# Transformer block with attention, pooling and shared plus routed experts

A Trainium2 kernel in raw Bass, and a series of changes to it. Each change is traced through the code, then its result is given.

After attention, pooling and routing, the kernel walks blocks of 128 token rows through a shared expert and the routed experts. The sync engine loads expert weights into two slots of `RAW`; the scalar engine copies each piece into the high half of `WS`, and a subtraction writes the residual into the low half, so that `parts` forms each product from three matmuls for each `k`. In each of up to 272 blocks the tensor engine runs a gate/up product into `B[7]`, transposes the next rows, runs a down product into `B[4]` and `B[5]` from the `hh` and `hl` that the preceding block left, and transposes `hb` into `B[6]`. GpSimd gathers rows ahead into `xg` and scatters `ys` into `acc_tab` with an add. Counting semaphores such as `y_done`, `hT_a`, `hT_sb` and `y_v`, each compared in the loop with `b` plus 1 or 2, order the engines.

## The inputs

The reference program's inputs, by name, type and shape:

~~~text
x: float32 [1, 2048, 1024]
c: float32 [1, 1024]
positions: int32 [1, 2048]
ada_w: float32 [1, 1024, 6144]
ada_b: float32 [1, 6144]
norm1_g: float32 [1, 1024]
w_in: float32 [1, 1024, 1280]
attn_sinks: float32 [1, 8]
pool_w: float32 [1, 4, 128, 128]
pool_scale: float32 [1, 512]
w_out: float32 [1, 1024, 1024]
norm2_g: float32 [1, 1024]
w_router: float32 [1, 1024, 128]
router_bias: float32 [1, 128]
w_gate_e: float32 [1, 128, 1024, 256]
w_up_e: float32 [1, 128, 1024, 256]
w_down_e: float32 [1, 128, 256, 1024]
w_sh_gate: float32 [1, 1024, 256]
w_sh_up: float32 [1, 1024, 256]
w_sh_down: float32 [1, 256, 1024]
final_g: float32 [1024]
~~~

## The kernel

This version passes the check below. Parts that the changes do not touch are left out, as marked.

~~~python
import concourse.bass as bass
from concourse import mybir
from contextlib import ExitStack
import numpy as np
P = 128
T = 2048
D = 1024
KD = D // P
NT = T // P
HD = 64
NH = 8
QW = NH * HD
KVW = 2 * HD
PW = 512
NPG = 4
POOL_WINDOWS = (2, 4, 8, 16)
IN = QW + 2 * KVW + PW
ROT = 16
E = 128
F = 256
TOPK = 8
NG = 8
GE = E // NG
TOPG = 4
ROUTED_SCALE = 2.5
EPS = 1e-6
PAD = T
EW = 6144
SLOTS = 2
UNROLL = 8
AHEAD = 4
ACT_PER_TILE = 7
DVE_PER_TILE = 43
TAB = 3 * P
NTABS = 10
GUW = 4096
PIECE = 1024
NEG = -1e30
COLS = dict(ident=P, band0=NPG * P, band=NPG * P, bandp=NPG * P, tri=P, cum=P, iota=P, base=P,
            blk=3, after=3, start=3, shrec=2 * NT, k128=16, inv=ROT, iotag=NG, tok=NT)
AT = {}
# ... lines 42 to 45 left out
NCONST = _n
def constants():
    c = np.zeros((P, NCONST), np.float32)
    def put(name, a):
        at, w = AT[name]
        c[:, at:at + w] = np.broadcast_to(a, (P, w))
    s, t = np.arange(P)[:, None], np.arange(P)[None, :]
    put("ident", np.eye(P))
    eye = np.eye(P)
    first, cur, prev = [], [], []
# ... lines 56 to 81 left out
    def __init__(self, eng, sem):
        self.eng, self.sem, self.base, self.n = eng, sem, 0, 0
    def link(self, ins):
        ins.then_inc(self.sem, 1)
        self.n += 1
        self.wait()
    def mark(self, ins):
        ins.then_inc(self.sem, 1)
        self.n += 1
    def wait(self):
        self.eng.wait_ge(self.sem, self.base + self.n)
def build(nc, A, out):
    f32, i32, u32, bf16 = mybir.dt.float32, mybir.dt.int32, mybir.dt.uint32, mybir.dt.bfloat16
    ALU, ACT, AX = mybir.AluOpType, mybir.ActivationFunctionType, mybir.AxisListType
    ctx = ExitStack()
    ctx.enter_context(nc.allow_non_contiguous_dma(reason="a few small vectors, columns of 4 bytes"))
    with ctx:
        def sb(name, shape, dt=f32):
            return ctx.enter_context(nc.sbuf_tensor(name, shape, dt))
        def sem(name):
            return ctx.enter_context(nc.semaphore(name))
        h2_tab = nc.dram_tensor("h2_tab", [T + P, D], f32).ap()
        acc_tab = nc.dram_tensor("acc_tab", [T + P, D], f32).ap()
        rec_tab = nc.dram_tensor("rec_tab", [(E + 1) * T, 2], i32).ap()
        row_tab = nc.dram_tensor("row_tab", [NTABS * P], i32).ap()
        cst = sb("cst", [P, NCONST])
        def C(name):
            at, w = AT[name]
            return cst[:, at:at + w]
        ident = C("ident")
        f32r = mybir.dt.float32r
        arena = sb("arena", [P, 48000])
        arena_at = nc.sbuf_base - 4 * 48000
        W = arena[:, 0:25600]
# ... lines 116 to 127 left out
        S = arena[:, 25600:42880]
        cut = [0]
        def take(*shape):
            n = int(np.prod(shape))
            a = S[:, cut[0]:cut[0] + n]
            cut[0] += n
            if len(shape) == 2:
                a = a.rearrange("p (a b) -> p a b", a=shape[0])
            return a
# ... lines 137 to 152 left out
        PT = take(NH, P)
# ... lines 154 to 169 left out
        NSTRIP = 3
# ... lines 171 to 176 left out
        smallc = sb("smallc", [P, 256])
        col = lambda n, w=1: smallc[:, n:n + w]
        ssq1, v1, l1, y1, t1, r1 = (col(n) for n in range(6))
        ssq2, v2, l2, y2, t2, r2 = (col(n) for n in range(6, 12))
# ... lines 181 to 192 left out
        offi = sb("offi", [P, NTABS], i32)
        tab = cst[0:1, AT["band0"][0]:AT["band0"][0] + (NTABS + 1) * P].bitcast(i32)
        nblk_i = sb("nblk_i", [1, 2], i32)
        rec = sb("rec", [P, UNROLL, 2], i32)
        recf = rec[:, :, :].bitcast(f32)
        PB = ctx.enter_context(nc.psum_tensor("PB", [P, 8, 512], f32))
        B = [PB[:, n, :] for n in range(8)]
        names = """c_wt c_cst c_pos c_ada0 c_ada1 c_ada2 c_win c_small c_vec c_rest settled z_pool z_fill z_rec z_dve
            p_mod p_xT p_sc p_rk p_proj p_bd p_h2T p_PT p_rt p_pv p_py p_qkT p_wo
            a_c a_trig a_xT a_exp a_qk a_u a_h2T a_PT a_rt a_v a_aT a_qkT a_sq1 a_y1 a_sq2 a_y2 a_ch
            v_c v_cb v_mod v_trig v_wo v_x1 v_sub v_v1 v_v2 v_h2 v_P v_rank v_recs v_rope v_mx v_PT v_yT v_mask v_xn v_ch v_c16
            s_xin s_xres st_x1 st_h2 st_rec
            e_cnt e_nb e_cum e_off e_tab e_row e_thr
            w_gu w_dn a_hig a_hid v_spg v_spd rec_ld xg_r0 xg_r1 xg_r2 xg_r3 xg_used gu_done eg_done h_ready hT_a hT_sb xgT_a xgT_v y_done y_v added
            f_in0 f_in1 f_in2 f_in3 f_in4 f_sq f_v f_ln f_y f_out f_st f_g f_go f_ch""".split()
        s = {n: sem(n) for n in names}
        def W8(eng, name, val):
            if isinstance(val, int) and val <= 0:
                return
            eng.wait_ge(s[name], val)
        def settle(eng):
            eng.sem_inc(s["settled"], 1)
        def ok(j):
            return not isinstance(j, int) or 0 <= j < NT
        def tiles(eng, step, chain=None, per_tile=0):
            for i in range(-2, 2):
                step(i)
            if chain:
                n0 = chain.n
            with eng.Fori(2, 14) as i:
                if chain:
                    chain.base, chain.n = eng.snap(i * per_tile + (n0 - 2 * per_tile)), 0
                step(i)
                if chain:
# ... lines 227 to 231 left out
        def rows(table, i):
            return table[bass.ds(i * P, P), :]
        def over(name, width, at, dt=f32):
            return nc.alloc_sbuf_tensor_at(name, [P, width], dt, offset=arena_at + 4 * at)
        RAW = over("RAW", SLOTS * EW, 0)
        WS = over("WS", 2 * SLOTS * EW, SLOTS * EW, f32r)
        WSf = WS[:, :].bitcast(f32)
        xg = [arena[:, 36864 + n * D:36864 + (n + 1) * D] for n in range(AHEAD)]
        XR = over("XR", 2 * D, 40960, f32r)
# ... lines 241 to 243 left out
        HR = over("HR", 512, 45056, f32r)
        hh, hl = (HR[:, n * F:(n + 1) * F].rearrange("p (k n) -> p k n", k=2) for n in range(2))
        hhf = HR[:, 0:F].bitcast(f32).rearrange("p (k n) -> p k n", k=2)
        hb = arena[:, 45568:45824]
        eg = arena[:, 45824:46080]
        FG = arena[:, 46080:47104]
# ... lines 250 to 255 left out
        def _(sp):
# ... lines 257 to 261 left out
            def strip(m):
                n = m % NSTRIP
                sp.dma_start(ada[n], ada_w[:, :, 512 * m:512 * (m + 1)]).then_inc(s[f"c_ada{n}"], 16)
                sp.dma_start(adab[n], A["ada_b"][0:1, 512 * m:512 * (m + 1)].to_broadcast([P, 512])).then_inc(s[f"c_ada{n}"], 16)
# ... lines 266 to 294 left out
            def step(i):
                if ok(i + 2) and not (isinstance(i, int) and i == -2):
                    W8(sp, "v_xn", i + 2)
                    sp.dma_start(xin, rows(A["x"][0], i + 2)).then_inc(s["s_xin"], 16)
# ... lines 299 to 308 left out
            def load(m, slot, part):
                at = slot * EW
                if isinstance(m, int) and m == 0:
                    src = lambda name: A[{"gate": "w_sh_gate", "up": "w_sh_up", "down": "w_sh_down"}[name]][0].rearrange("(k p) n -> p k n", p=P)
                else:
                    e = sp.value_load(tab[0:1, bass.ds(m + (9 * P - 1), 1)] if not isinstance(m, int) else tab[0:1, 9 * P + m - 1:9 * P + m],
                                      min_val=0, max_val=E - 1)
                    src = lambda name: A[f"w_{name}_e"][0, bass.ds(e, 1)].rearrange("a (k p) n -> p (a k) n", p=P)
                if part == "gu":
                    guv = RAW[:, at:at + GUW].rearrange("p (k a n) -> p k a n", k=KD, a=2)
                    sp.dma_start(guv[:, :, 0, :], src("gate")).then_inc(s["w_gu"], 16)
                    sp.dma_start(guv[:, :, 1, :], src("up")).then_inc(s["w_gu"], 16)
                else:
                    sp.dma_start(RAW[:, at + GUW:at + EW].rearrange("p (k n) -> p k n", k=2),
                                 src("down")).then_inc(s["w_dn"], 16)
            sp.wait_ge(s["p_proj"], NT)
            load(0, 0, "gu")
# ... lines 326 to 328 left out
            sp.wait_ge(s["e_row"], 16)
            sp.dma_start(tab[:, 0:NTABS * P], row_tab.rearrange("(a n) -> a n", a=1)).then_inc(s["e_tab"], 16)
            sp.wait_ge(s["e_tab"], 16)
            sp.wait_ge(s["p_wo"], NT)
            nload = sp.value_load(nblk_i[0:1, 1:2], min_val=TOPK + 1, max_val=E + 1)
            sp.wait_ge(s["w_gu"], 32)
            load(1, 1, "gu")
            sp.wait_ge(s["w_dn"], 16)
            load(1, 1, "dn")
            with sp.Fori(1, E // SLOTS + 1) as q:
                for n in range(SLOTS):
                    m = sp.snap(q * SLOTS + n)
                    with sp.If(m < nload):
                        sp.wait_ge(s["w_gu"], m * 32)
                        settle(sp)
                        sp.wait_ge(s["v_spg"], m - 1)
                        settle(sp)
                        load(m, n, "gu")
                        sp.wait_ge(s["w_dn"], m * 16)
                        settle(sp)
                        sp.wait_ge(s["v_spd"], m - 1)
                        settle(sp)
                        load(m, n, "dn")
            sp.wait_ge(s["w_gu"], nload * 32)
            settle(sp)
            sp.wait_ge(s["w_dn"], nload * 16)
            settle(sp)
            sp.dma_start(FG, A["final_g"].rearrange("(a n) -> a n", a=1).to_broadcast([P, D])).then_inc(s["f_g"], 16)
            sp.wait_ge(s["f_go"], 1)
            for n, (lo, hi) in enumerate(groups):
                sp.dma_start(fa[:, lo:hi, :], acc_tab[lo * P:hi * P, :].rearrange("(t p) n -> p t n", p=P)).then_inc(s[f"f_in{n}"], 16)
            for t in range(NT):
                sp.wait_ge(s["f_out"], t + 1)
# ... lines 362 to 364 left out
        def _(g):
# ... lines 366 to 371 left out
            for n in range(2):
                at = T + n * (P // 2)
                g.dma_start(acc_tab[at:at + P // 2, :], zeros[0:P // 2, :]).then_inc(s["added"], 16)
            def step(i):
                if ok(i - 2):
                    W8(g, "v_recs", i - 1)
                    settle(g)
                    for j in range(TOPK):
                        g.indirect_dma_start(rec_tab, bass.IndirectOffsetOnAxis(ap=posi[:, j:j + 1], axis=0),
                                             recs[:, j, :].bitcast(i32), None).then_inc(s["st_rec"], 16)
            g.wait_ge(s["z_fill"], 48)
# ... lines 383 to 388 left out
            g.wait_ge(s["st_x1"], 16 * NT)
            nblk = g.value_load(nblk_i[0:1, 0:1], min_val=NT + 1, max_val=NT + 255)
            def load_rec(b, slot):
                off = g.value_load(tab[0:1, bass.ds(b + 1, 1)] if not isinstance(b, int) else tab[0:1, b + 1:b + 2],
                                   min_val=0, max_val=(E + 1) * T - P)
                g.dma_start(rec[:, slot, :], rec_tab[bass.ds(off, P), :]).then_inc(s["rec_ld"], 16)
            def gather(n):
                settle(g)
                g.indirect_dma_start(xg[n % AHEAD], None, h2_tab,
                                     bass.IndirectOffsetOnAxis(ap=rec[:, n % UNROLL, 0:1], axis=0)).then_inc(s[f"xg_r{n % AHEAD}"], 16)
            for n in range(AHEAD + 2):
                load_rec(n, n)
            g.wait_ge(s["rec_ld"], 16 * (AHEAD + 2))
            for n in range(AHEAD):
                gather(n)
            with g.Fori(0, (256 + NT) // UNROLL) as q:
                with g.If(q * UNROLL < nblk + 1):
                    for n in range(UNROLL):
                        b = g.snap(q * UNROLL + n)
                        with g.If(b < nblk + 1):
                            g.wait_ge(s["xg_used"], b + 1)
                            g.wait_ge(s["rec_ld"], b * 16 + 16 * (AHEAD + 2))
                            gather(n + AHEAD)
                            g.wait_ge(s["y_v"], b + 2)
                            g.wait_ge(s["added"], b * 16 + 32)
                            settle(g)
                            g.indirect_dma_start(acc_tab, bass.IndirectOffsetOnAxis(ap=rec[:, (n - 1) % UNROLL, 0:1], axis=0),
                                                 ys[(n - 1) % 2], None, compute_op=ALU.add).then_inc(s["added"], 16)
                            load_rec(b + (AHEAD + 2), (n + AHEAD + 2) % UNROLL)
                    settle(g)
            g.wait_ge(s["added"], nblk * 16 + 48)
            g.wait_ge(s["rec_ld"], nblk * 16 + 16 * (AHEAD + 3))
            g.sem_inc(s["f_go"], 1)
        @block.scalar
        def _(act):
            ch = Chain(act, s["a_ch"])
            A_ = nc.scalar.activation
            act.wait_ge(s["c_vec"], 16)
            A_(smallc[:, 8:16], smallc[:, 0:8], ACT.Exp, scale=-1.0).then_inc(s["a_c"], 1)
            act.wait_ge(s["v_trig"], 2)
            A_(trig[:, 0], trig[:, 0], ACT.Sin)
            A_(trig[:, 1], trig[:, 1], ACT.Sin).then_inc(s["a_trig"], 1)
# ... lines 431 to 491 left out
            act.wait_ge(s["e_thr"], 1)
            nblk = act.value_load(nblk_i[0:1, 0:1], min_val=NT + 1, max_val=NT + 255)
            def upper(m, pieces):
                for k in pieces:
                    if isinstance(m, int):
                        r0, w0 = (m & 1) * EW + k * PIECE, (m & 1) * (2 * EW) + k * PIECE
                        to, of = WS[:, w0:w0 + PIECE], RAW[:, r0:r0 + PIECE]
                    else:
                        r0, w0 = act.snap((m & 1) * EW + k * PIECE), act.snap((m & 1) * (2 * EW) + k * PIECE)
                        to, of = WS[:, bass.ds(w0, PIECE)], RAW[:, bass.ds(r0, PIECE)]
                    nc.scalar.copy(to, of).then_inc(s["a_hig" if k < 4 else "a_hid"], 1)
            def rows_upper():
                for n in range(2):
                    A_(xh[:, 4 * n:4 * n + 4, :], B[2 + n].rearrange("p (a b) -> p a b", a=4), ACT.Copy).then_inc(s["xgT_a"], 1)
            act.wait_ge(s["w_gu"], 32)
            upper(0, range(4))
            act.wait_ge(s["xg_used"], 1)
            rows_upper()
            act.wait_ge(s["w_dn"], 16)
            upper(0, range(4, 6))
            act.wait_ge(s["w_gu"], 64)
            upper(1, range(4))
            with act.Fori(0, (256 + NT) // UNROLL) as q:
                with act.If(q * UNROLL < nblk + 1):
                    for n in range(UNROLL):
                        b = act.snap(q * UNROLL + n)
                        with act.If(b < nblk + 1):
                            md = act.value_load(tab[0:1, bass.ds(b + (6 * P + 1), 1)], min_val=0, max_val=E)
                            mg = act.value_load(tab[0:1, bass.ds(b + (6 * P + 2), 1)], min_val=0, max_val=E)
                            act.wait_ge(s["gu_done"], b + 2)
                            A_(eg, B[7][:, 0:F], ACT.Silu).then_inc(s["eg_done"], 1)
                            act.wait_ge(s["xg_used"], b + 2)
                            rows_upper()
                            with act.If(mg > 0):
                                act.wait_ge(s["w_gu"], mg * 32 + 32)
                                settle(act)
                                upper(mg, range(4))
                            act.wait_ge(s["y_done"], b + 1)
                            A_(hh, B[6][:, 0:F].rearrange("p (a b) -> p a b", a=2), ACT.Copy).then_inc(s["hT_a"], 1)
                            with act.If(md > 0):
                                act.wait_ge(s["w_dn"], md * 16 + 16)
                                settle(act)
                                upper(md, range(4, 6))
                            settle(act)
                    settle(act)
            for n, (lo, hi) in enumerate(groups):
                act.wait_ge(s[f"f_in{n}"], 16)
                for t in range(lo, hi):
                    A_(fsq[:, t, :], fa[:, t, :], ACT.Square, accum_out=fss[:, t:t + 1]).then_inc(s["f_sq"], 1)
                act.wait_ge(s["f_v"], n + 1)
                A_(fl[:, lo:hi], fv[:, lo:hi], ACT.Ln).then_inc(s["f_ln"], 1)
                act.wait_ge(s["f_ln"], n + 1)
                A_(fy[:, lo:hi], fl[:, lo:hi], ACT.Exp, scale=-0.5).then_inc(s["f_y"], 1)
        @block.vector
        def _(v):
            ch = Chain(v, s["v_ch"])
            V = nc.vector
# ... lines 549 to 562 left out
            MAGIC = 12582912.0
# ... lines 564 to 573 left out
            LIM = 3.1415925
# ... lines 575 to 592 left out
            v.wait_ge(s["st_h2"], 16)
            v.wait_ge(s["added"], 32)
            V.memset(uP, 0.0)
            V.memset(vE, 0.0)
# ... lines 597 to 599 left out
            def rstd(ssq, vv, y, t, r, ready, got, n):
                W8(v, ready[0], n)
                V.tensor_scalar(vv, ssq, 1.0 / D, EPS, ALU.mult, ALU.add).then_inc(s[ready[1]], 1)
                W8(v, got, n if ready[0] != "f_y" else n + 1)
                W8(v, ready[1], n)
                link(V.tensor_tensor(t, y, y, ALU.mult))
                link(V.tensor_tensor(t, t, vv, ALU.mult))
                link(V.tensor_scalar(t, t, -0.5, 1.5, ALU.mult, ALU.add))
                link(V.tensor_tensor(r, t, y, ALU.mult))
            def step(i):
# ... lines 610 to 615 left out
                if ok(i):
                    W8(v, "p_sc", i + 1)
                    V.tensor_scalar(sc[:, 0:4, :], B[0].rearrange("p (a b) -> p a b", a=4), HD ** -0.5, None, ALU.mult)
                    link(V.tensor_scalar(sc[:, 4:8, :], B[1].rearrange("p (a b) -> p a b", a=4), HD ** -0.5, None, ALU.mult))
                    if isinstance(i, int) and i == 0:
                        link(V.memset(sc[0:HD, :, HD:P], NEG))
                    link(V.tensor_reduce(smax, sc, AX.X, ALU.max))
                    link(V.tensor_tensor(smax, smax, sinkb[:, :], ALU.max))
                    V.tensor_tensor(sexp, sinkb[:, :], smax, ALU.subtract)
                    V.tensor_tensor(sc, sc, smax.unsqueeze(2).to_broadcast([P, NH, P]), ALU.subtract).then_inc(s["v_sub"], 1)
                if ok(i - 1):
                    rstd(ssq2, v2, y2, t2, r2, ("a_sq2", "v_v2"), "a_y2", i)
# ... lines 628 to 638 left out
                if ok(i - 2):
# ... lines 640 to 646 left out
                    V.tensor_copy(recs[:, :, 1], s8)
                    tk = toki[:, bass.ds(i - 2, 1)] if not isinstance(i, int) else toki[:, i - 2:i - 1]
                    V.tensor_copy(recs[:, :, 0].bitcast(i32), tk.to_broadcast([P, TOPK])).then_inc(s["v_recs"], 1)
                if ok(i + 1):
                    W8(v, "a_qk", i + 2)
                    W8(v, "a_trig", 1)
                    cosv = trig[:, 0, bass.ds(i + 1, 1), :] if not isinstance(i, int) else trig[:, 0, i + 1:i + 2, :]
                    sinv_ = trig[:, 1, bass.ds(i + 1, 1), :] if not isinstance(i, int) else trig[:, 1, i + 1:i + 2, :]
                    V.tensor_tensor(ropeA, qk[:, :, 0:ROT], cosv.to_broadcast([P, NH + 2, ROT]), ALU.mult)
                    V.tensor_tensor(ropeB[:, :, 0:8], qk[:, :, 8:16], sinv_[:, :, 0:8].to_broadcast([P, NH + 2, 8]), ALU.mult)
# ... lines 657 to 669 left out
                if ok(i - 1):
# ... lines 671 to 674 left out
                    link(V.tensor_tensor(choice, scores, rbias[:, :], ALU.add))
                    settle(v)
                    for g_ in range(NG):
                        last = V.max(m8g[:, 8 * g_:8 * g_ + 8], choice[:, GE * g_:GE * (g_ + 1)])
                    link(last)
                    m3 = m8g.rearrange("p (g n) -> p g n", g=NG)
                    link(V.tensor_tensor(gs, m3[:, :, 0], m3[:, :, 1], ALU.add))
                    settle(v)
                    link(V.max(gm8, gs))
                    settle(v)
                    link(V.max_index(gi[:, :], gm8, gs))
                    link(V.tensor_copy(gif, gi[:, :]))
# ... lines 687 to 692 left out
                    link(V.tensor_tensor(cv, cv, gneg.unsqueeze(2).to_broadcast([P, NG, GE]), ALU.add))
                    settle(v)
                    link(V.max(m8, choice))
                    settle(v)
                    V.max_index(ei[:, :], m8, choice)
                    settle(v)
                    link(V.match_replace(repl, m8, choice, -3e38))
                    W8(v, "p_rk", i - 1)
# ... lines 701 to 715 left out
            tiles(v, step, ch, DVE_PER_TILE)
            link(V.tensor_tensor(rk, base, C("base"), ALU.subtract))
            v.sem_inc(s["e_cnt"], 1)
            v.wait_ge(s["e_nb"], 1)
# ... lines 720 to 743 left out
            link(V.tensor_tensor(gm8[:, 0:3], gm8[:, 0:3], C("start"), ALU.max))
            link(V.tensor_tensor(gm[:, 0:3], C("blk"), gm8[:, 0:3], ALU.subtract))
            V.tensor_scalar(s8[:, 0:3], gm[:, 0:3], 0.0, None, ALU.is_equal)
            link(V.tensor_scalar(gneg[:, 0:3], gm[:, 0:3], float(P), None, ALU.mult))
# ... lines 748 to 756 left out
            V.tensor_copy(offi[:, 9:10], gs[:, 4:5]).then_inc(s["e_off"], 1)
            V.memset(HR[:, :].bitcast(f32), 0.0).then_inc(s["hT_sb"], 1)
            v.wait_ge(s["hT_sb"], 1)
            v.sem_inc(s["y_v"], 1)
            v.sem_inc(s["e_thr"], 1)
            v.wait_ge(s["e_tab"], 16)
            nblk = v.value_load(nblk_i[0:1, 0:1], min_val=NT + 1, max_val=NT + 255)
            def lower(m, pieces, done=None):
                for k in pieces:
                    if isinstance(m, int):
                        r0, w0 = (m & 1) * EW + k * PIECE, (m & 1) * (2 * EW) + k * PIECE
                        hi, lo, raw = WSf[:, w0:w0 + PIECE], WS[:, w0 + EW:w0 + EW + PIECE], RAW[:, r0:r0 + PIECE]
                    else:
                        r0, w0 = v.snap((m & 1) * EW + k * PIECE), v.snap((m & 1) * (2 * EW) + k * PIECE)
                        hi, lo, raw = WSf[:, bass.ds(w0, PIECE)], WS[:, bass.ds(w0 + EW, PIECE)], RAW[:, bass.ds(r0, PIECE)]
                    if k < 4:
                        v.wait_ge(s["a_hig"], m * 4 + (k + 1))
                    else:
                        v.wait_ge(s["a_hid"], m * 2 + (k - 3))
                    last = V.tensor_tensor(lo, raw, hi, ALU.subtract)
                if done:
                    last.then_inc(s[done], 1)
            def rows_lower(count):
                for n in range(2):
                    v.wait_ge(s["xgT_a"], count * 2 + (n + 1))
                    V.tensor_tensor(xl[:, 4 * n:4 * n + 4, :], B[2 + n].rearrange("p (a b) -> p a b", a=4),
                                    xhf[:, 4 * n:4 * n + 4, :], ALU.subtract).then_inc(s["xgT_v"], 1)
            lower(0, range(4), "v_spg")
            rows_lower(0)
            lower(0, range(4, 6), "v_spd")
            lower(1, range(4), "v_spg")
            with v.Fori(0, (256 + NT) // UNROLL) as q:
                with v.If(q * UNROLL < nblk + 1):
                    for n in range(UNROLL):
                        b = v.snap(q * UNROLL + n)
                        with v.If(b < nblk + 1):
                            md = v.value_load(tab[0:1, bass.ds(b + (6 * P + 1), 1)], min_val=0, max_val=E)
                            mg = v.value_load(tab[0:1, bass.ds(b + (6 * P + 2), 1)], min_val=0, max_val=E)
                            v.wait_ge(s["eg_done"], b + 1)
                            V.tensor_tensor(hb, eg, B[7][:, F:2 * F], ALU.mult).then_inc(s["h_ready"], 1)
                            v.wait_ge(s["xg_used"], b + 2)
                            rows_lower(b + 1)
                            with v.If(mg > 0):
                                lower(mg, range(4), "v_spg")
                            v.wait_ge(s["y_done"], b + 1)
                            v.wait_ge(s["added"], b * 16 + 16)
                            for c in range(2):
                                last = V.scalar_tensor_tensor(out=ys[(n - 1) % 2][:, c * 512:(c + 1) * 512], in0=B[4 + c], scalar=recf[:, (n - 1) % UNROLL, 1:2],
                                                              in1=G2[:, c * 512:(c + 1) * 512], op0=ALU.mult, op1=ALU.mult)
                            last.then_inc(s["y_v"], 1)
                            v.wait_ge(s["hT_a"], b + 1)
                            V.tensor_tensor(hl, B[6][:, 0:F].rearrange("p (a b) -> p a b", a=2), hhf, ALU.subtract).then_inc(s["hT_sb"], 1)
                            with v.If(md > 0):
                                lower(md, range(4, 6), "v_spd")
                            settle(v)
                    settle(v)
            v.wait_ge(s["f_g"], 16)
            fch = Chain(v, s["f_ch"])
            for n, (lo, hi) in enumerate(groups):
                vv, yy, tt, rr = (a[:, lo:hi] for a in (fv, fy, ft, fr))
                v.wait_ge(s["f_sq"], hi)
                V.tensor_scalar(vv, fss[:, lo:hi], 1.0 / D, EPS, ALU.mult, ALU.add).then_inc(s["f_v"], 1)
                v.wait_ge(s["f_y"], n + 1)
                v.wait_ge(s["f_v"], n + 1)
                fch.link(V.tensor_tensor(tt, yy, yy, ALU.mult))
                fch.link(V.tensor_tensor(tt, tt, vv, ALU.mult))
                fch.link(V.tensor_scalar(tt, tt, -0.5, 1.5, ALU.mult, ALU.add))
                fch.link(V.tensor_tensor(rr, tt, yy, ALU.mult))
                for t in range(lo, hi):
                    V.scalar_tensor_tensor(out=fa[:, t, :], in0=fa[:, t, :], scalar=fr[:, t:t + 1], in1=FG, op0=ALU.mult, op1=ALU.mult).then_inc(s["f_out"], 1)
        @block.tensor
        def _(pe):
            mm, tr = nc.tensor.matmul, nc.tensor.transpose
            pe.wait_ge(s["v_cb"], 1)
            for m in range(12):
# ... lines 832 to 836 left out
            def transposes(banks, src, name):
                for k in range(KD):
                    last = tr(B[banks[k // 4]][:, (k % 4) * P:(k % 4 + 1) * P], src[:, k * P:(k + 1) * P], ident)
                last.then_inc(s[name], 1)
            def step(i):
# ... lines 842 to 844 left out
                if ok(i):
                    W8(pe, "a_qkT", i + 1)
                    settle(pe)
                    for h in range(NH):
                        g_, j = h // 4, h % 4
# ... lines 850 to 869 left out
                if ok(i):
                    W8(pe, "a_u", i + 1)
                    bd = C("band0") if isinstance(i, int) and i == 0 else C("band")
                    for g_ in range(NPG):
                        cs = slice(g_ * P, (g_ + 1) * P)
# ... lines 875 to 880 left out
                if ok(i):
                    W8(pe, "v_P", i + 1)
                    for h in range(NH):
                        last = tr(B[h // 4][:, (h % 4) * P:(h % 4 + 1) * P], sc[:, h, :], ident)
                    last.then_inc(s["p_PT"], 1)
                if ok(i - 1):
# ... lines 887 to 894 left out
                if ok(i):
# ... lines 896 to 900 left out
                    O = B[0].rearrange("p (a b) -> p a b", a=4)
# ... lines 902 to 909 left out
                if ok(i + 1):
# ... lines 911 to 913 left out
                    for k in range(4):
                        tr(B[6][:, k * P:(k + 1) * P], qkf[:, k * P:(k + 1) * P], ident)
                    last = tr(B[7][:, 0:P], qkf[:, 4 * P:5 * P], ident)
                    last.then_inc(s["p_qkT"], 1)
                if ok(i):
# ... lines 919 to 931 left out
            pe.wait_ge(s["e_cnt"], 1)
            tr(B[6][:, 0:P], rk, ident).then_inc(s["e_nb"], 1)
            pe.wait_ge(s["e_cnt"], 2)
            mm(B[6][:, P:2 * P], scores, C("cum"), start=True, stop=True)
            mm(B[6][:, 2 * P:3 * P], sg[:, 0:E], C("cum"), start=True, stop=True).then_inc(s["e_nb"], 1)
            pe.wait_ge(s["e_tab"], 16)
            pe.wait_ge(s["e_thr"], 1)
            nblk = pe.value_load(nblk_i[0:1, 0:1], min_val=NT + 1, max_val=NT + 255)
            pe.sem_inc(s["gu_done"], 1)
            pe.wait_ge(s["xg_r0"], 16)
            transposes((2, 3), xg[0], "xg_used")
            def parts(bank, hi, lo, w, K):
                for k in range(K):
                    mm(bank, hi[:, k, :], w(k, 0), start=(k == 0), stop=False)
                    mm(bank, hi[:, k, :], w(k, EW), start=False, stop=False)
                    last = mm(bank, lo[:, k, :], w(k, 0), start=False, stop=(k == K - 1))
                return last
            with pe.Fori(0, (256 + NT) // UNROLL) as q:
                with pe.If(q * UNROLL < nblk + 1):
                    for n in range(UNROLL):
                        b = pe.snap(q * UNROLL + n)
                        with pe.If(b < nblk + 1):
                            l1 = pe.value_load(tab[0:1, bass.ds(b + (3 * P + 1), 1)], min_val=0, max_val=E)
                            at = pe.snap((l1 & 1) * (2 * EW))
                            pe.wait_ge(s["v_spg"], l1 + 1)
                            pe.wait_ge(s["xgT_a"], b * 2 + 2)
                            pe.wait_ge(s["xgT_v"], b * 2 + 2)
                            parts(B[7], xh, xl, lambda k, o: WS[:, bass.ds(at + (o + k * 512), 512)], KD).then_inc(s["gu_done"], 1)
                            m = n + 1
                            pe.wait_ge(s[f"xg_r{m % AHEAD}"], (q * (UNROLL // AHEAD) + (m // AHEAD + 1)) * 16)
                            transposes((2, 3), xg[m % AHEAD], "xg_used")
                            l0 = pe.value_load(tab[0:1, bass.ds(b + 3 * P, 1)], min_val=0, max_val=E)
                            pe.wait_ge(s["y_v"], b + 1)
                            pe.wait_ge(s["hT_sb"], b + 1)
                            pe.wait_ge(s["v_spd"], l0 + 1)
                            at0 = pe.snap((l0 & 1) * (2 * EW))
                            down_w = lambda c: lambda k, o: WS[:, bass.ds(at0 + (o + GUW + k * D + c * 512), 512)]
                            parts(B[4], hh, hl, down_w(0), 2)
                            pe.wait_ge(s["h_ready"], b + 1)
                            for k in range(2):
                                tr(B[6][:, k * P:(k + 1) * P], hb[:, k * P:(k + 1) * P], ident)
                            parts(B[5], hh, hl, down_w(1), 2).then_inc(s["y_done"], 1)
                    settle(pe)
_INS = ["x", "c", "positions", "ada_w", "ada_b", "norm1_g", "w_in", "attn_sinks", "pool_w", "pool_scale", "w_out",
        "norm2_g", "w_router", "router_bias", "w_gate_e", "w_up_e", "w_down_e", "w_sh_gate", "w_sh_up", "w_sh_down",
        "final_g"]
def kernel(**inputs):
    import concourse.bacc as _bacc
    from concourse.bass_utils import run_bass_kernel_spmd as _run
    nc = _bacc.Bacc("TRN2", target_bir_lowering=False, num_devices=1)
    arrays, aps = {}, {}
    for name in _INS:
        arrays[f"in_{name}"] = np.ascontiguousarray(inputs[name])
    arrays["in_consts"] = constants()
    for name in _INS + ["consts"]:
        a = arrays[f"in_{name}"]
        aps[name] = nc.dram_tensor(f"in_{name}", a.shape, mybir.dt.from_np(a.dtype), kind="ExternalInput").ap()
    o = nc.dram_tensor("out_0", (T, D), mybir.dt.float32, kind="ExternalOutput").ap()
# ... lines 990 to 993 left out
~~~

## The check

Each version is built for the chip and then run in the instruction-level simulator with its race detector on. The run must end, and the outputs must be finite and agree with the reference within bounds. A version can fail by a data race (a PSUM bank conflict among them), a semaphore race, a deadlock, NaN or inf, wrong values, a read of memory that it has not written, or a refusal by the build. The simulator fills memory that was never written with NaN and refuses most reads of bytes that still belong to an earlier tile.

## Change 1, to the kernel above

~~~diff
--- before.py
+++ after.py
@@ -203,7 +203,7 @@
             v_c v_cb v_mod v_trig v_wo v_x1 v_sub v_v1 v_v2 v_h2 v_P v_rank v_recs v_rope v_mx v_PT v_yT v_mask v_xn v_ch v_c16
             s_xin s_xres st_x1 st_h2 st_rec
             e_cnt e_nb e_cum e_off e_tab e_row e_thr
-            w_gu w_dn a_hig a_hid v_spg v_spd rec_ld xg_r0 xg_r1 xg_r2 xg_r3 xg_used gu_done eg_done h_ready hT_a hT_sb xgT_a xgT_v y_done y_v added
+            w_gu w_dn a_hig a_hid v_spg g_spd rec_ld xg_r0 xg_r1 xg_r2 xg_r3 xg_used gu_done eg_done h_ready hT_a hT_sb xgT_a xgT_v y_done y_v added
             f_in0 f_in1 f_in2 f_in3 f_in4 f_sq f_v f_ln f_y f_out f_st f_g f_go f_ch""".split()
         s = {n: sem(n) for n in names}
         def W8(eng, name, val):
@@ -346,7 +346,7 @@
                         load(m, n, "gu")
                         sp.wait_ge(s["w_dn"], m * 16)
                         settle(sp)
-                        sp.wait_ge(s["v_spd"], m - 1)
+                        sp.wait_ge(s["g_spd"], m - 1)
                         settle(sp)
                         load(m, n, "dn")
             sp.wait_ge(s["w_gu"], nload * 32)
@@ -401,6 +401,19 @@
             g.wait_ge(s["rec_ld"], 16 * (AHEAD + 2))
             for n in range(AHEAD):
                 gather(n)
+            def lower(m):
+                for k in (4, 5):
+                    if isinstance(m, int):
+                        r0, w0 = (m & 1) * EW + k * PIECE, (m & 1) * (2 * EW) + k * PIECE
+                        hi, lo, raw = WSf[:, w0:w0 + PIECE], WS[:, w0 + EW:w0 + EW + PIECE], RAW[:, r0:r0 + PIECE]
+                    else:
+                        r0, w0 = g.snap((m & 1) * EW + k * PIECE), g.snap((m & 1) * (2 * EW) + k * PIECE)
+                        hi, lo, raw = WSf[:, bass.ds(w0, PIECE)], WS[:, bass.ds(w0 + EW, PIECE)], RAW[:, bass.ds(r0, PIECE)]
+                    g.wait_ge(s["a_hid"], m * 2 + (k - 3))
+                    settle(g)
+                    last = g.tensor_tensor(lo, raw, hi, ALU.subtract)
+                last.then_inc(s["g_spd"], 1)
+            lower(0)
             with g.Fori(0, (256 + NT) // UNROLL) as q:
                 with g.If(q * UNROLL < nblk + 1):
                     for n in range(UNROLL):
@@ -415,6 +428,10 @@
                             g.indirect_dma_start(acc_tab, bass.IndirectOffsetOnAxis(ap=rec[:, (n - 1) % UNROLL, 0:1], axis=0),
                                                  ys[(n - 1) % 2], None, compute_op=ALU.add).then_inc(s["added"], 16)
                             load_rec(b + (AHEAD + 2), (n + AHEAD + 2) % UNROLL)
+                            md = g.value_load(tab[0:1, bass.ds(b + (6 * P + 1), 1)], min_val=0, max_val=E)
+                            with g.If(md > 0):
+                                lower(md)
+                            settle(g)
                     settle(g)
             g.wait_ge(s["added"], nblk * 16 + 48)
             g.wait_ge(s["rec_ld"], nblk * 16 + 16 * (AHEAD + 3))
@@ -769,10 +786,7 @@
                     else:
                         r0, w0 = v.snap((m & 1) * EW + k * PIECE), v.snap((m & 1) * (2 * EW) + k * PIECE)
                         hi, lo, raw = WSf[:, bass.ds(w0, PIECE)], WS[:, bass.ds(w0 + EW, PIECE)], RAW[:, bass.ds(r0, PIECE)]
-                    if k < 4:
-                        v.wait_ge(s["a_hig"], m * 4 + (k + 1))
-                    else:
-                        v.wait_ge(s["a_hid"], m * 2 + (k - 3))
+                    v.wait_ge(s["a_hig"], m * 4 + (k + 1))
                     last = V.tensor_tensor(lo, raw, hi, ALU.subtract)
                 if done:
                     last.then_inc(s[done], 1)
@@ -783,14 +797,12 @@
                                     xhf[:, 4 * n:4 * n + 4, :], ALU.subtract).then_inc(s["xgT_v"], 1)
             lower(0, range(4), "v_spg")
             rows_lower(0)
-            lower(0, range(4, 6), "v_spd")
             lower(1, range(4), "v_spg")
             with v.Fori(0, (256 + NT) // UNROLL) as q:
                 with v.If(q * UNROLL < nblk + 1):
                     for n in range(UNROLL):
                         b = v.snap(q * UNROLL + n)
                         with v.If(b < nblk + 1):
-                            md = v.value_load(tab[0:1, bass.ds(b + (6 * P + 1), 1)], min_val=0, max_val=E)
                             mg = v.value_load(tab[0:1, bass.ds(b + (6 * P + 2), 1)], min_val=0, max_val=E)
                             v.wait_ge(s["eg_done"], b + 1)
                             V.tensor_tensor(hb, eg, B[7][:, F:2 * F], ALU.mult).then_inc(s["h_ready"], 1)
@@ -806,8 +818,6 @@
                             last.then_inc(s["y_v"], 1)
                             v.wait_ge(s["hT_a"], b + 1)
                             V.tensor_tensor(hl, B[6][:, 0:F].rearrange("p (a b) -> p a b", a=2), hhf, ALU.subtract).then_inc(s["hT_sb"], 1)
-                            with v.If(md > 0):
-                                lower(md, range(4, 6), "v_spd")
                             settle(v)
                     settle(v)
             v.wait_ge(s["f_g"], 16)
@@ -963,7 +973,7 @@
                             l0 = pe.value_load(tab[0:1, bass.ds(b + 3 * P, 1)], min_val=0, max_val=E)
                             pe.wait_ge(s["y_v"], b + 1)
                             pe.wait_ge(s["hT_sb"], b + 1)
-                            pe.wait_ge(s["v_spd"], l0 + 1)
+                            pe.wait_ge(s["g_spd"], l0 + 1)
                             at0 = pe.snap((l0 & 1) * (2 * EW))
                             down_w = lambda c: lambda k, o: WS[:, bass.ds(at0 + (o + GUW + k * D + c * 512), 512)]
                             parts(B[4], hh, hl, down_w(0), 2)
~~~

The subtraction that forms the low part of the down weights moves from the vector engine to a GpSimd function `lower`, and `g_spd` replaces `v_spd`. Two things are to be checked: whether `lower(md)` overwrites its slot of `WS` only after the tensor engine's last read of that slot, and whether GpSimd's waits on `a_hid` and `y_v` can always be met before the tensor engine needs `g_spd`.

The tensor engine reads the low down half in `parts(B[4], ...)` and `parts(B[5], ...)`, and `y_done` rides on the last matmul. The vector engine waits for `y_done` at `b + 1` before it lifts `y_v` to `b + 2`, and `lower(md)` stands behind `g.wait_ge(s["y_v"], b + 2)`. Down reads through block `b` are thus over. The same entry, `b + (6 * P + 1)`, lets the scalar engine overwrite the slot's high half in block `b`, so no later block needs the old expert. By the Trainium skill's page "GPSIMD Engine Reference", each core finishes its share of one instruction before the next, and completion needs all eight; `g_spd` on piece 5 covers piece 4. The sync engine's down load for `m` waits for `g_spd` at `m - 1`, so neither that load nor the scalar copy that follows it overwrites what `lower(m - 2)` reads.

In block `b` GpSimd needs `y_v` and `a_hid` from block `b` of the others. That entry formerly drove the vector engine's call behind `y_done` at `b + 1`, so an `l0` awaited in block `b` was counted before the loop or in an earlier block. The vector engine's `added` at `b * 16 + 16` needs the scatter of block `b - 2`, and the tensor engine's `xg` rows the gather of block `b - 3`. Every chain descends to `lower(0)`, which follows the first four gathers.

Verdict: it passes the check.

Result: the version passed the check.

## Change 2, to the kernel above

~~~diff
--- before.py
+++ after.py
@@ -203,7 +203,7 @@
             v_c v_cb v_mod v_trig v_wo v_x1 v_sub v_v1 v_v2 v_h2 v_P v_rank v_recs v_rope v_mx v_PT v_yT v_mask v_xn v_ch v_c16
             s_xin s_xres st_x1 st_h2 st_rec
             e_cnt e_nb e_cum e_off e_tab e_row e_thr
-            w_gu w_dn a_hig a_hid v_spg v_spd rec_ld xg_r0 xg_r1 xg_r2 xg_r3 xg_used gu_done eg_done h_ready hT_a hT_sb xgT_a xgT_v y_done y_v added
+            w_gu w_dn a_hig a_hid v_spg v_spd rec_ld xg_r0 xg_r1 xg_r2 xg_r3 xg_used gu_done eg_done h_ready hT_tr hT_a hT_sb xgT_a xgT_v y_done y_v added
             f_in0 f_in1 f_in2 f_in3 f_in4 f_sq f_v f_ln f_y f_out f_st f_g f_go f_ch""".split()
         s = {n: sem(n) for n in names}
         def W8(eng, name, val):
@@ -526,7 +526,7 @@
                                 act.wait_ge(s["w_gu"], mg * 32 + 32)
                                 settle(act)
                                 upper(mg, range(4))
-                            act.wait_ge(s["y_done"], b + 1)
+                            act.wait_ge(s["hT_tr"], b + 1)
                             A_(hh, B[6][:, 0:F].rearrange("p (a b) -> p a b", a=2), ACT.Copy).then_inc(s["hT_a"], 1)
                             with act.If(md > 0):
                                 act.wait_ge(s["w_dn"], md * 16 + 16)
@@ -951,6 +951,7 @@
                     for n in range(UNROLL):
                         b = pe.snap(q * UNROLL + n)
                         with pe.If(b < nblk + 1):
+                            l0 = pe.value_load(tab[0:1, bass.ds(b + 3 * P, 1)], min_val=0, max_val=E)
                             l1 = pe.value_load(tab[0:1, bass.ds(b + (3 * P + 1), 1)], min_val=0, max_val=E)
                             at = pe.snap((l1 & 1) * (2 * EW))
                             pe.wait_ge(s["v_spg"], l1 + 1)
@@ -960,17 +961,17 @@
                             m = n + 1
                             pe.wait_ge(s[f"xg_r{m % AHEAD}"], (q * (UNROLL // AHEAD) + (m // AHEAD + 1)) * 16)
                             transposes((2, 3), xg[m % AHEAD], "xg_used")
-                            l0 = pe.value_load(tab[0:1, bass.ds(b + 3 * P, 1)], min_val=0, max_val=E)
                             pe.wait_ge(s["y_v"], b + 1)
                             pe.wait_ge(s["hT_sb"], b + 1)
                             pe.wait_ge(s["v_spd"], l0 + 1)
                             at0 = pe.snap((l0 & 1) * (2 * EW))
-                            down_w = lambda c: lambda k, o: WS[:, bass.ds(at0 + (o + GUW + k * D + c * 512), 512)]
-                            parts(B[4], hh, hl, down_w(0), 2)
+                            for c in range(2):
+                                last = parts(B[4 + c], hh, hl, lambda k, o: WS[:, bass.ds(at0 + (o + GUW + k * D + c * 512), 512)], 2)
+                            last.then_inc(s["y_done"], 1)
                             pe.wait_ge(s["h_ready"], b + 1)
                             for k in range(2):
-                                tr(B[6][:, k * P:(k + 1) * P], hb[:, k * P:(k + 1) * P], ident)
-                            parts(B[5], hh, hl, down_w(1), 2).then_inc(s["y_done"], 1)
+                                last = tr(B[6][:, k * P:(k + 1) * P], hb[:, k * P:(k + 1) * P], ident)
+                            last.then_inc(s["hT_tr"], 1)
                     settle(pe)
 _INS = ["x", "c", "positions", "ada_w", "ada_b", "norm1_g", "w_in", "attn_sinks", "pool_w", "pool_scale", "w_out",
         "norm2_g", "w_router", "router_bias", "w_gate_e", "w_up_e", "w_down_e", "w_sh_gate", "w_sh_up", "w_sh_down",
~~~

The tensor engine now runs both down products before the two transposes of `hb`, raises `y_done` after the products and a new `hT_tr` after the transposes, and the scalar copy into `hh` waits on `hT_tr`. Two things are to be checked: whether `hT_tr` at `b + 1` implies that all reads of `hh` have finished, and whether `B[6]` and `hb` stay ordered now that `y_done` precedes the transposes.

In each block the tensor engine issues six matmuls into `B[4]`, six into `B[5]`, then two transposes, and `hT_tr` rides on the second transpose. `hh` is read by four matmuls of each product. A transpose is itself a matmul, and the Trainium skill's page "TensorE: Matmul & The Clock Gate" says that matmuls start and complete in program order. One increment per block gives `b + 1`, and that count covers all eight reads of `hh`; the copy that waits on it overwrites finished data. The count also covers both products' reads of `WS`, which `upper(md, range(4, 6))` overwrites behind the copy.

`y_done` at `b + 1` now releases the vector engine before the transposes, but the code behind that wait reads `B[4]` and `B[5]` and writes `ys`. Its read of `B[6]` stands behind `hT_a`, which follows the scalar copy and so `hT_tr`. Bank 6 passes from transposes to copy to subtraction, and the transposes of block `b + 1` wait for `hT_sb` at `b + 2`. The next write of `hb` follows the vector engine's own wait for `hT_a` at `b + 1`, after the transposes have read it. `h_ready`, awaited before the transposes, is raised ahead of the vector engine's `y_done` wait, so no circle forms.

Verdict: it passes the check.

Result: the version passed the check.

## Change 3, on top of change 1

This one passes the check and is taken as given; later changes start from it.

~~~diff
--- before.py
+++ after.py
@@ -203,7 +203,7 @@
             v_c v_cb v_mod v_trig v_wo v_x1 v_sub v_v1 v_v2 v_h2 v_P v_rank v_recs v_rope v_mx v_PT v_yT v_mask v_xn v_ch v_c16
             s_xin s_xres st_x1 st_h2 st_rec
             e_cnt e_nb e_cum e_off e_tab e_row e_thr
-            w_gu w_dn a_hig a_hid v_spg g_spd rec_ld xg_r0 xg_r1 xg_r2 xg_r3 xg_used gu_done eg_done h_ready hT_a hT_sb xgT_a xgT_v y_done y_v added
+            w_gu w_dn a_hig a_hid v_spg g_spd rec_ld xg_r0 xg_r1 xg_r2 xg_r3 xg_used gu_done eg_done h_ready hT_tr hT_a hT_sb xgT_a xgT_v y_done y_v added
             f_in0 f_in1 f_in2 f_in3 f_in4 f_sq f_v f_ln f_y f_out f_st f_g f_go f_ch""".split()
         s = {n: sem(n) for n in names}
         def W8(eng, name, val):
@@ -979,7 +979,8 @@
                             parts(B[4], hh, hl, down_w(0), 2)
                             pe.wait_ge(s["h_ready"], b + 1)
                             for k in range(2):
-                                tr(B[6][:, k * P:(k + 1) * P], hb[:, k * P:(k + 1) * P], ident)
+                                last = tr(B[6][:, k * P:(k + 1) * P], hb[:, k * P:(k + 1) * P], ident)
+                            last.then_inc(s["hT_tr"], 1)
                             parts(B[5], hh, hl, down_w(1), 2).then_inc(s["y_done"], 1)
                     settle(pe)
 _INS = ["x", "c", "positions", "ada_w", "ada_b", "norm1_g", "w_in", "attn_sinks", "pool_w", "pool_scale", "w_out",
~~~

## Change 4, on top of change 3

~~~diff
--- before.py
+++ after.py
@@ -543,7 +543,7 @@
                                 act.wait_ge(s["w_gu"], mg * 32 + 32)
                                 settle(act)
                                 upper(mg, range(4))
-                            act.wait_ge(s["y_done"], b + 1)
+                            act.wait_ge(s["hT_tr"], b + 1)
                             A_(hh, B[6][:, 0:F].rearrange("p (a b) -> p a b", a=2), ACT.Copy).then_inc(s["hT_a"], 1)
                             with act.If(md > 0):
                                 act.wait_ge(s["w_dn"], md * 16 + 16)
~~~

The scalar engine's copy of `B[6]` into `hh` waits on `hT_tr` at `b + 1` in place of `y_done` at `b + 1`. Two things are to be checked: whether both transposes into `B[6]` are complete when `hT_tr` reaches `b + 1`, and whether the reads of `hh` by `parts(B[5], hh, hl, down_w(1), 2)` are finished before the copy overwrites it.

`hT_tr` rides on the transpose with `k` = 1, the second of the two into `B[6]`. Matmuls on the tensor engine complete in program order, so `hT_tr` at `b + 1` means that both halves of `B[6][:, 0:F]` are written and that the product into `B[4]` has finished with `hh`. The copy reads columns that are complete.

`parts(B[5], hh, hl, down_w(1), 2)` is issued after those transposes. Four of its six matmuls take `hh` as their stationary operand, and its completion is signalled by `y_done`. The scalar engine's other waits on the tensor engine in the block, `gu_done` at `b + 2` and `xg_used` at `b + 2`, are raised before the product into `B[4]`. In block 0 the copy can start at `hT_tr` = 1 and write `hh` while the `B[5]` matmuls are still reading it.

`hl` is safe, because the vector engine awaits `y_done` before it writes there. `upper(md, range(4, 6))` loses the same order against reads of `WS` where `md` takes the slot of `l0`, but it stands behind the copy, so the race on `hh` is met first.

Verdict: it fails with a data race.

Result: the version failed with a data race.

~~~text
RaceCondition: Single-core race (core 0)
WRITE(HR_52) without proper synchronization with prior op READ(HR_52) which is PE instruction #1925, but this WRITE is only synchronized with PE instructions through #1923.
Prior Instruction I-6691 :  PE Matmult out=[dt.float32@PB_set+2560:[[4096, 128], [1, 512]]] in=[dt.float32r@WS_50_set:R[PE_tmp_6689][[24576, 128], [1, 512]], dt.float32r@HR_52_set:[[512, 128], [1, 128]]] start_tensor_calc=False stop_tensor_calc=False tile_size=(128, 128) tile_position=(0, 0) 
Current Instruction I-2095 : ACT Activation wait:S[hT_tr]>=R[Activation_tmp_2091] out=[dt.float32r@HR_52_set:[[512, 128], [1, 256]]] in=[dt.float32@PB_set+3072:[[4096, 128], [1, 256]], 0, 1, 0] func=ActivationFunctionType.Copy  update:S[hT_a]++1
~~~
